# Transformer layer with prefill attention, paged decode, convolution branches, cross-attention and feed-forward

A Trainium2 kernel in Tile, and a series of changes to it. Each change is traced through the code, then its result is given.

The kernel keeps activations transposed, 512 prefill columns and 8 decode columns per tile, and multiplies them by weight tiles split into high and low `F32R` parts. Each product in PSUM is handed to a generator such as `post_q` or `post_v`, which later matmul tiles advance, so vector and scalar work runs beside the next product. The generator `decode`, advanced by `step`, fetches pages of cached keys into the five slots of tag `pg`, scores them against `qz`, keeps the scores in `Sd`, forms a softmax and multiplies its weights `Dt` by pages of cached values. Tile derives the data waits from the tiles that instructions read and write, while `issue_after`, `behind` and `high_priority` only shape the issue order.

## The kernel

This version passes the check below. Parts that the changes do not touch are left out, as marked.

~~~python
from contextlib import ExitStack, nullcontext
import numpy as np
import concourse.bass as bass
import concourse.tile as tile
from concourse import mybir
from concourse._compat import with_exitstack
F32 = mybir.dt.float32
F32R = mybir.dt.float32r
I32 = mybir.dt.int32
AF = mybir.ActivationFunctionType
ALU = mybir.AluOpType
AX = mybir.AxisListType
PSUM = bass.MemoryType.PSUM
P = 128
D = 1024
NT = 520
NP = 512
NS = 8
H2 = 260
KT = 8
EPS = 1e-6
PARTS = 4
AHEAD = 60
WB = [3, 3, 3]
LA = 3
HLB = 37
CR = "k0 k1 q0 q1 q2 q3 k2 v0 v1 k3 v2 v3"
ZS = [0, 0, 0, 1, 0, 1, 1, 1, 1, 1, 1, 1, 1, 1, 1, 1, 0, 1, 1, 1, 0, 1, 1, 0, 1, 0]
WARM = 2
# ... lines 30 to 32 left out
SQ = 4
TB = 10
SLOPES = [2.0 ** (-2.0 * (i + 1)) for i in range(4)]
ZQ, ZK, ZV, ZBX, ZBB, ZBC, ZCA, ZCG, ZDU, ZDV, ZG = 0, 4, 8, 12, 14, 16, 18, 20, 22, 24, 26
# ... lines 37 to 39 left out
COL = {}
# ... lines 41 to 44 left out
NCOL = _o
_cn = [("ident", 128), ("ones", 128), ("blk", 128), ("tril", 128), ("dbias", 512), ("sel", 32), ("xsel", 32),
       ("ext", 32), ("doff", 4), ("lama", 1), ("lamb", 1)]
CC = {}
# ... lines 49 to 52 left out
NCC = _o
NC1 = CC["tril"][0]
def constants():
    c = np.zeros((P, NCC), np.float32)
    def put(n, v):
        c[:, CC[n][0]:CC[n][1]] = v
# ... lines 59 to 64 left out
    put("dbias", -sl[:, None] * (512 - np.arange(512))[None, :])
    put("doff", -sl[:, None] * 512.0 * (3 - np.arange(4))[None, :])
    r = p % 32
    col = np.arange(32)
    put("sel", ((r[:, None] // 2) == col[None, :] // 4) & ((p[:, None] // 32) == col[None, :] % 4))
    xs, xh = col // 4, col % 4
    put("xsel", p[:, None] == (32 * (xs % 4) + 4 * (xs // 4) + xh)[None, :])
# ... lines 72 to 75 left out
    q, k = p[:, None], np.arange(512)[None, :] - 384
    bias = np.stack([np.where(q >= k, -s * (q - k), -1e30) for s in SLOPES], 1).astype(np.float32)
    return c, np.ascontiguousarray(bias)
@with_exitstack
def layer(ctx: ExitStack, tc: tile.TileContext, I: dict, O: dict):
    nc = tc.nc
    V, S, PE, SP, GP = nc.vector, nc.scalar, nc.tensor, nc.sync, nc.gpsimd
    cst = ctx.enter_context(tc.tile_pool(name="cst", bufs=1))
    wp = ctx.enter_context(tc.tile_pool(name="wp", bufs=2))
    hp = ctx.enter_context(tc.tile_pool(name="hp", bufs=1))
    tp = ctx.enter_context(tc.tile_pool(name="tp", bufs=1))
    sp = ctx.enter_context(tc.tile_pool(name="sp", bufs=1))
    pg = ctx.enter_context(tc.tile_pool(name="pg", bufs=2, space=PSUM))
    pm = ctx.enter_context(tc.tile_pool(name="pm", bufs=3, space=PSUM))
    pd = ctx.enter_context(tc.tile_pool(name="pd", bufs=1, space=PSUM))
    def gtile():
        return pg.tile([P, 2, 512], F32, tag="g", name="g")
    def mtile():
        return pm.tile([P, 512], F32, tag="m", name="m")
    def dtile():
        return pd.tile([P, 512], F32, tag="d", name="d")
    def T(dt=F32, n=NT, bufs=TB):
        return tp.tile([P, n], dt, tag="t", name="t", bufs=bufs)
    def HL(dt=F32R, shape=None):
        return hp.tile(shape or [P, NT], dt, tag="hl", name="hl", bufs=HLB)
    def pool(name, **kw):
        cm = tc.tile_pool(name=name, bufs=1, **kw)
        return cm, cm.__enter__()
    def SM(n=8):
        return sp.tile([P, n], F32, tag="s%d" % n, name="s", bufs=16 if n <= 8 else 6)
    def two(t):
        return t[:, 0:NT].rearrange("p (a b) -> p a b", a=2)
    def gv(ps):
        return ps[:, :, 0:H2]
    def f(t):
        return t.bitcast(F32)
    def hilo(src, hi, lo):
        S.copy(hi, src)
        V.tensor_tensor(out=lo, in0=src, in1=f(hi), op=ALU.subtract)
    def hilo_g(src, hi, lo, g):
        S.activation(hi, src, AF.Copy, scale=g)
        V.scalar_tensor_tensor(out=lo, in0=src, scalar=g, in1=f(hi), op0=ALU.mult, op1=ALU.subtract)
    crossed = [("wx" + x[0], int(x[1])) for x in CR.split()]
    zorder = [ZQ, ZQ + 1, ZQ + 2, ZQ + 3, ZK, ZV, ZK + 1, ZV + 1, ZBX, ZBC, ZBB, ZK + 2, ZV + 2, ZDV, ZDV + 1, ZK + 3, ZV + 3,
# ... lines 120 to 131 left out
    def weights(name, i):
        while len(ahead) < LA and order:
            ahead.append((order[-1], split_weights(*order.pop())))
        (n, j), w = ahead.pop(0)
        assert (n, j) == (name, i), (n, j, name, i)
        return w
    def split_weights(name, i):
        src = I[name][i]
        w = wp.tile([P, KT, P], F32, tag="w", name="w", bufs=WB[0])
        SP.dma_start(out=w, in_=src.rearrange("p (k c) -> p k c", k=KT))
        wh = wp.tile([P, KT, P], F32R, tag="wh", name="wh", bufs=WB[1])
        wl = wp.tile([P, KT, P], F32R, tag="wl", name="wl", bufs=WB[2])
        S.copy(wh, w)
        free.add(V.tensor_tensor(out=wl, in0=w, in1=f(wh), op=ALU.subtract).ins.name)
        return wh, wl
    def first_weights():
        j = order.pop()
        src = I[j[0]][j[1]].rearrange("p (k c) -> p k c", k=KT)
        w = wp.tile([P, KT, P], F32, tag="w", name="w", bufs=WB[0])
        wh = wp.tile([P, KT, P], F32R, tag="wh", name="wh", bufs=WB[1])
        wl = wp.tile([P, KT, P], F32R, tag="wl", name="wl", bufs=WB[2])
# ... lines 153 to 155 left out
        for sl in parts:
            SP.dma_start(out=w[:, sl], in_=src[:, sl])
            yield
        for sl in parts:
            tc.keep_in_program_order(S.copy(wh[:, sl], w[:, sl]))
            free.add(V.tensor_tensor(out=wl[:, sl], in0=w[:, sl], in1=f(wh)[:, sl], op=ALU.subtract).ins.name)
            yield
    free, evac = set(), [None, 0]
    def pin():
        traced = nc.cur_bb.bb.instructions
        if evac[0] is not None:
            for i in traced[evac[1]:]:
                if i.engine == evac[0].engine and i.name not in free and i is not evac[0]:
                    tc.add_manual_dep(i, evac[0].name, mybir.DependencyInfo(
                        mybir.DependencyClass.NoSync, mybir.DependencyReason.DATA), reason="pin")
        evac[1] = len(traced)
    PE_last = [None]
    def mm3(outs, wh, wl, xh, xl, first, last):
        for n, (w, x) in enumerate(((wh, xh), (wh, xl), (wl, xh))):
            for o, sl in outs:
                m = PE.matmul(o, lhsT=w, rhs=x[sl], start=first and n == 0, stop=last and n == 2)
        return m
    A0 = (slice(None), slice(0, H2))
    A1 = (slice(None), slice(H2, NT))
    def banks(ps):
        return [p[:, 0:H2] for p in ps] if isinstance(ps, list) else [ps[:, i, 0:H2] for i in range(2)]
    def gemm(ps, W, xs, first=True, last=True, k0=0, apart=False):
        wh, wl = W
        outs = [(p, sl) for p, sl in zip(banks(ps), (A0, A1))]
        for o in [outs[:1], outs[1:]] if apart else [outs]:
            for i, (xh, xl) in enumerate(xs):
                PE_last[0] = mm3(o, wh[:, k0 + i], wl[:, k0 + i], xh, xl, first and i == 0, last and i == len(xs) - 1)
    def colsum(mat, srcs):
        out = []
        for sl in (slice(0, H2), slice(H2, NT)):
            ps = mtile()
            for i, s in enumerate(srcs):
                PE.matmul(ps[:, 0:H2], lhsT=mat, rhs=s[:, sl], start=i == 0, stop=i == len(srcs) - 1)
            out.append((ps[:, 0:H2], sl))
        return out
    def rsqrt(src, n, v, y, a):
        for i, sl in src:
            S.activation(v[:, sl], i, AF.Identity, scale=-1.0 / n, bias=NEPS)
        with tc.issue_after(tables[-1].ins):
            S.activation(y, v, AF.Ln, scale=-1.0)
        S.activation(y, y, AF.Exp, scale=-0.5, bias=LNHALF)
        S.activation(a, y, AF.Square, scale=2.0)
        V.tensor_tensor(out=a, in0=a, in1=v, op=ALU.mult)
        V.scalar_tensor_tensor(out=v, in0=a, scalar=3.0, in1=y, op0=ALU.add, op1=ALU.mult)
    little = cst.tile([P, 2], F32, name="little")
    NEPS, LNHALF = little[:, 0:1], little[:, 1:2]
# ... lines 207 to 209 left out
    def lnexp():
        tables.append(tc.keep_in_program_order(S.preload_act_table_set("natural_log_exp_and_others")))
    def rstd(mat, srcs, n, y, v=None):
        v, a = v if v is not None else T(), T()
        rsqrt(colsum(mat, srcs), n, v, y, a[:, 0:NT])
        return v
    cc = cst.tile([P, NCC], F32, name="cc")
    cols = cst.tile([P, NCOL], F32, name="cols")
    wsT = cst.tile([P, 4, P], F32, name="wsT")
    bsr = cst.tile([P, 2, P], F32, name="bsr")
    stb = cst.tile([P, 2, NS, 2], F32, name="stb")
    stc = cst.tile([P, 2, NS, 30], F32, name="stc")
    pt = cst.tile([1, 128], I32, name="pt")
    def cv(n):
        return cc[:, CC[n][0]:CC[n][1]]
    def col(n, i=0):
        return cols[:, COL[n] + i:COL[n] + i + 1]
    ident, ones, blk = cv("ident"), cv("ones"), cv("blk")
    SP.dma_start(out=cols[:, 0:8], in_=I["cols"][:, 0:8])
    lnexp()
# ... lines 230 to 232 left out
    for i in range(WARM):
        PE.matmul(ps, lhsT=idle[:, 0:P], rhs=idle[:, 0:512], start=True, stop=True)
    xr, xs = [HL(F32) for k in range(KT)], [(HL(), HL()) for k in range(KT)]
    first = [first_weights() for i in range(2)]
# ... lines 237 to 246 left out
    acc = tp.tile([P, NT], F32, tag="ss", name="ss", bufs=1)
    def squared(k):
        tc.keep_in_program_order(S.activation(acc if k == 0 else xr[k], xr[k], AF.Square))
        if k % SQ:
            V.tensor_tensor(out=squares[-1], in0=squares[-1], in1=xr[k], op=ALU.add)
        else:
            squares.append(xr[k] if k else acc)
    squares = []
    for k in range(KT):
        (hi, lo), g = xs[k], col("gmix", k)
        for sl in halves if k == 0 else [slice(0, NT)]:
            tc.keep_in_program_order(S.activation(hi[:, sl], xr[k][:, sl], AF.Copy, scale=g))
            V.scalar_tensor_tensor(out=lo[:, sl], in0=xr[k][:, sl], scalar=g, in1=f(hi)[:, sl], op0=ALU.mult, op1=ALU.subtract)
            if k % 2 == 0 and sl.start == 0:
                next(first[0])
# ... lines 262 to 267 left out
    def Rtile():
        return tp.tile([P, NT], F32, tag="R", name="R", bufs=1)
    lam = cst.tile([P, 8], F32, name="lamc")
    LAM, LAMROW = lam[:, 4:5], lam[:, 5:6]
    sc = cst.tile([P, 4], F32, name="sc")
    def parameters():
        lamt, lp = T()[:, 0:256], T()[:, 0:128]
        SP.dma_start(out=pt, in_=I["pt"])
        SP.dma_start(out=lamt, in_=I["lam"])
        SP.dma_start(out=cc[:, NC1:], in_=I["cc"][:, NC1:])
# ... lines 278 to 282 left out
        V.tensor_tensor(out=lp[:, 64:128], in0=lamt[:, 128:192], in1=lamt[:, 192:256], op=ALU.mult)
        V.tensor_reduce(out=lam[:, 0:2], in_=lp.rearrange("p (a b) -> p a b", a=2), axis=AX.X, op=ALU.add)
        S.activation(lam[:, 2:4], lam[:, 0:2], AF.Exp)
        V.tensor_tensor(out=lam[:, 4:5], in0=lam[:, 2:3], in1=lam[:, 3:4], op=ALU.subtract)
        V.tensor_scalar(out=lam[:, 4:5], in0=lam[:, 4:5], scalar1=0.2, scalar2=None, op0=ALU.add)
        V.tensor_tensor(out=lam[:, 5:6], in0=lam[:, 4:5], in1=cv("lamb"), op=ALU.mult)
        V.tensor_tensor(out=lam[:, 5:6], in0=lam[:, 5:6], in1=cv("lama"), op=ALU.add)
        V.tensor_scalar(out=sc[:, 0:1], in0=col("gq"), scalar1=0.125, scalar2=None, op0=ALU.mult)
        V.tensor_scalar(out=sc[:, 1:2], in0=col("gsub"), scalar1=0.8, scalar2=None, op0=ALU.mult)
        V.tensor_scalar(out=sc[:, 2:3], in0=col("gxq"), scalar1=128.0 ** -0.5, scalar2=None, op0=ALU.mult)
        V.tensor_tensor(out=wsT, in0=wsT, in1=cv("tril").rearrange("p (o t) -> p o t", o=1).broadcast_to([P, 4, P]), op=ALU.mult)
    pending, flows, fresh = [], [], [False]
    def behind():
        return tc.issue_after(PE_last[0].ins)
    def onward(ps):
        with tc.high_priority(offset=AHEAD), behind():
            return [p for p in ps if next(p, True) is None]
    def advance():
        fresh[0] = False
        new = pending[-1]
        pin()
        n = len(nc.cur_bb.bb.instructions)
        with tc.high_priority(offset=AHEAD):
            alive = next(new, True) is None
            evac[0] = next((i for i in nc.cur_bb.bb.instructions[n:] if i.engine == mybir.EngineType.DVE), evac[0])
        pending[:] = onward(pending[:-1]) + [new] * alive
        flows[:] = onward(flows)
    def go():
        if fresh[0]:
            advance()
        else:
            pending[:] = onward(pending)
            flows[:] = onward(flows)
    def flush():
        while fresh[0] or pending or flows:
            go()
    def take(post):
        if fresh[0]:
            advance()
        pending.append(post)
        fresh[0] = True
    def run(name, i, src, post, steps=0, k0=0, W=None, apart=False):
        ps = [mtile(), mtile()] if apart else gtile()
        W = W or weights(name, i)
        gemm(ps, W, src, k0=k0, apart=apart)
        take(post(ps))
        step(steps)
        return W
    def pair(names, src, posts):
        ps = [gtile() for n in names]
        Ws = [weights(*n) for n in names]
        for k in range(KT):
            for p, (wh, wl) in zip(ps, Ws):
                gemm(p, (wh[:, k:], wl[:, k:]), src[k:k + 1], first=k == 0, last=k == KT - 1)
        for p, post in zip(ps, posts):
            take(post(p))
    def ztile(i, post, steps=0):
        run("win", i, xs, post, steps)
    def zmul(ps, Rt, out=None):
        t = out if out is not None else T()
        V.tensor_tensor(out=two(t), in0=gv(ps), in1=two(Rt), op=ALU.mult)
        return t
    def square(z):
        sq = T()
        S.activation(sq, z, AF.Square)
        return sq
    def headnorm(z, sq, mat, n, g):
        y = rstd(mat, [sq], n, sq)
        V.scalar_tensor_tensor(out=z, in0=z, scalar=g, in1=y, op0=ALU.mult, op1=ALU.mult)
        return z
    dpc, dp = pool("dp")
    cpc, cp = pool("cp")
    ac, ap_ = pool("ap")
    bias = ap_.tile([P, 4, 512], F32, name="bias")
    qz = dp.tile([P, NS * 4 * 32], F32, tag="qz", name="qz")
    qkz = dp.tile([P, 4, 32], F32, tag="qkz", name="qkz")
    GP.memset(qz, 0.0)
    GP.memset(qkz, 0.0)
    vnew = dp.tile([P, 4, NS], F32, tag="vnew", name="vnew")
    qnew = dp.tile([P, 4, NS], F32, tag="qnew", name="qnew")
    ao = []
    last = []
    def fetch(dst, src, i):
        with tc.issue_after(last[-1].ins) if last else nullcontext():
            pid = SP.value_load(pt[0:1, i:i + 1], min_val=0, max_val=159)
        last.append(SP.dma_start(out=dst, in_=src[bass.ds(pid, 1)].rearrange("o p f -> p o f")))
    def pages():
        return dp.tile([P, 4, 512], F32, tag="pg", name="pg", bufs=5)
    exps = []
    def decode():
        Sd = dp.tile([P, 2048], F32, tag="pg", name="Sd", bufs=5)
        sd = dp.tile([P, 40], F32, tag="sd", name="sd")
        def loadk(n):
            kp = pages()
            for j in range(4):
                fetch(kp[:, j:j + 1], I["kc"], (n % NS) * 16 + 4 * (n // NS) + j)
            return kp
        def loadv(n):
            vp = pages()
            for i in range(4):
                fetch(vp[:, i:i + 1], I["vc"], (4 * (n // 16) + i) * 16 + n % 16)
            return vp
        held = [loadk(0), loadk(1)]
        yield
        held += [loadk(2), loadk(3)]
        yield
        for v in range(16):
            g, s0 = v // 4, 2 * (v % 4)
            if s0 == 0:
                ps = dtile()
            kps = [held.pop(0) for _ in range(2)]
            with behind():
                for s, kp in zip((s0, s0 + 1), kps):
                    for h in range(4):
                        PE.matmul(ps[32 * h:32 * h + 32, :], lhsT=qz[:, s * 128 + 32 * h:s * 128 + 32 * h + 32],
                                  rhs=kp[:, :, h * P:h * P + P], start=s == 0, stop=s == NS - 1)
            if s0 == NS - 2:
                V.tensor_tensor_reduce(out=Sd[:, 512 * g:512 * g + 512], in0=ps, in1=cv("dbias"), scale=1.0,
                                       scalar=-3e38, op0=ALU.add, op1=ALU.max, accum_out=sd[:, g:g + 1])
            for i in range(2 * v + 4, 2 * v + 6):
                held.append(loadk(i) if i < 32 else loadv(i - 32))
            yield
        pn = mtile()
        for h in range(4):
            PE.matmul(pn[32 * h:32 * h + 32, 0:2], lhsT=qkz[:, h, :], rhs=ones[:, 0:2], start=True, stop=True)
        V.tensor_copy(sd[:, 4:5], pn[:, 0:1])
        V.tensor_tensor(out=sd[:, 0:4], in0=sd[:, 0:4], in1=cv("doff"), op=ALU.add)
        V.tensor_reduce(out=sd[:, 5:6], in_=sd[:, 0:5], axis=AX.X, op=ALU.max)
        V.tensor_scalar(out=sd[:, 8:12], in0=cv("doff"), scalar1=sd[:, 5:6], scalar2=None, op0=ALU.subtract)
        V.tensor_tensor(out=sd[:, 12:13], in0=sd[:, 4:5], in1=sd[:, 5:6], op=ALU.subtract)
        for g in range(4):
            sl = Sd[:, 512 * g:512 * g + 512]
            S.activation(sl, sl, AF.Exp, bias=sd[:, 8 + g:9 + g], accum_out=sd[:, 16 + g:17 + g])
        exps.append(S.activation(sd[:, 20:21], sd[:, 12:13], AF.Exp))
        yield
        V.tensor_reduce(out=sd[:, 21:22], in_=sd[:, 16:21], axis=AX.X, op=ALU.add)
        V.reciprocal(sd[:, 22:23], sd[:, 21:22])
        V.tensor_tensor(out=sd[:, 22:23], in0=sd[:, 22:23], in1=LAMROW, op=ALU.mult)
        C = dp.tile([P, 32], F32, tag="C", name="C")
        V.tensor_scalar(out=C, in0=cv("sel"), scalar1=sd[:, 22:23], scalar2=None, op0=ALU.mult)
        pb = T()
        V.tensor_copy(pb[:, 0:P], sd[:, 20:21].broadcast_to([P, P]))
        yield
        ps = mtile()
        Dt = dp.tile([P, 16, 32], F32, tag="Dt", name="Dt")
        dn = dp.tile([P, 32], F32, tag="dn", name="dn")
        with behind():
            for q in range(16):
                PE.matmul(ps[:, 32 * q:32 * q + 32], lhsT=Sd[:, q * P:(q + 1) * P], rhs=C, start=True, stop=True)
        S.copy(Dt, ps.rearrange("p (a b) -> p a b", b=32))
        ps = mtile()
        with behind():
            PE.matmul(ps[:, 0:32], lhsT=pb[:, 0:P], rhs=C, start=True, stop=True)
        V.tensor_copy(dn, ps[:, 0:32])
        held.append(loadv(4))
        yield
        os_ = []
        for v in range(16):
            if v % 8 == 0:
                ps = dtile()
            vps = [held.pop(0) for _ in range(2)]
            with behind():
                for n, vp in zip((2 * v % 16, 2 * v % 16 + 1), vps):
                    for i in range(4):
                        PE.matmul(ps[32 * i:32 * i + 32, :], lhsT=Dt[:, n, :], rhs=vp[:, i, :], start=n == 0, stop=n == 15)
            if v % 8 == 7:
                ot = T()
                S.copy(ot[:, 0:512], ps)
                os_.append(ot)
            for i in range(2 * v + 5, 2 * v + 7):
                if i < 32:
                    held.append(loadv(i))
            yield
        ps = mtile()
        pe = ps[:, 0:32].rearrange("p (h s) -> p h s", h=4)
        ext = cv("ext").rearrange("p (r h i) -> p r h i", r=2, h=4)
        for h in range(4):
            for r in range(2):
                PE.matmul(pe[:, h, 4 * r:4 * r + 4], lhsT=os_[r][:, h * P:(h + 1) * P], rhs=ext[:, r, h, :], start=True, stop=True)
        o = dp.tile([P, 4, NS], F32, tag="o", name="o")
        V.tensor_tensor(out=o, in0=vnew, in1=dn.rearrange("p (s h) -> p h s", h=4), op=ALU.mult)
        V.tensor_tensor(out=o, in0=o, in1=pe, op=ALU.add)
        of = o.rearrange("p h s -> p (h s)")
        sq, v, a = SM(32), SM(32), SM(32)
        S.activation(sq, of, AF.Square)
        ps = mtile()
        PE.matmul(ps[:, 0:32], lhsT=ones, rhs=sq, start=True, stop=True)
        rsqrt([(ps[:, 0:32], slice(0, 32))], 128, v, sq, a)
        V.scalar_tensor_tensor(out=of, in0=of, scalar=sc[:, 1:2], in1=v, op0=ALU.mult, op1=ALU.mult)
        for h in range(4):
            hilo(o[:, h], ao[h][0][:, NP:NT], ao[h][1][:, NP:NT])
        yield
    dec = decode()
    def step(n=1):
        for _ in range(n):
            next(dec, None)
    def scores(h, qts):
        (qh, ql), (kh, kl) = qhl[h], khl[h]
        banks = [mtile(), mtile()]
        r = []
        for i, qt in enumerate(qts):
            n = P * (qt + 1)
            qs = slice(qt * P, qt * P + P)
            ps = [t[:, 256 * i:256 * i + n] for t in banks]
            for m, (a, b) in enumerate(((qh, kh), (qh, kl), (ql, kh))):
                for j in range(2):
                    rows = slice(64 * j, 64 * j + 64)
                    PE.matmul(ps[j], lhsT=a[rows, qs], rhs=b[rows, 0:n], start=m == 0, stop=m == 2)
            r.append((h, qt, ps))
        return [(h, qt, difference(h, qt, ps)) for h, qt, ps in r]
    def difference(h, qt, ps):
        n = P * (qt + 1)
        st = SM(8)
        pj = []
        for j in range(2):
            e = T()
            V.tensor_tensor_reduce(out=e[:, 0:n], in0=ps[j], in1=bias[:, h, 384 - qt * P:512], scale=1.0,
                                   scalar=-3e38, op0=ALU.add, op1=ALU.max, accum_out=st[:, j:j + 1])
            pj.append(e)
        V.tensor_scalar(out=st[:, 2:4], in0=st[:, 0:2], scalar1=-1.0, scalar2=None, op0=ALU.mult)
        for j in range(2):
            S.activation(pj[j][:, 0:n], pj[j][:, 0:n], AF.Exp, bias=st[:, 2 + j:3 + j], accum_out=st[:, 4 + j:5 + j])
        V.reciprocal(st[:, 6:8], st[:, 4:6])
        V.tensor_tensor(out=st[:, 7:8], in0=st[:, 7:8], in1=LAM, op=ALU.mult)
        S.activation(pj[1][:, 0:n], pj[1][:, 0:n], AF.Copy, scale=st[:, 7:8])
        V.scalar_tensor_tensor(out=pj[0][:, 0:n], in0=pj[0][:, 0:n], scalar=st[:, 6:7], in1=pj[1][:, 0:n], op0=ALU.mult,
                               op1=ALU.subtract)
        return pj[0]
    dhl = []
    def turned(h, qt, d):
        if qt % 2 == 0:
            dhl[:] = [ap_.tile([P, 4, 256], F32R, tag=t, name=t, bufs=1) for t in ("dh", "dl")]
        dh, dl = dhl
        n = P * (qt + 1)
        q = slice(qt % 2 * P, qt % 2 * P + P)
        ps = mtile()
        for k in range(qt + 1):
            PE.transpose(out=ps[:, k * P:(k + 1) * P], in_=d[:, k * P:(k + 1) * P], identity=ident)
        src = ps[:, 0:n].rearrange("p (k q) -> p k q", q=P)
        S.copy(dh[:, 0:qt + 1, q], src)
        V.tensor_tensor(out=dl[:, 0:qt + 1, q], in0=src, in1=f(dh)[:, 0:qt + 1, q], op=ALU.subtract)
        return values(h, qt // 2, dh, dl) if qt % 2 else None
    def values(h, pr, dh, dl):
        nk = 2 * pr + 2
        vh, vl = (t[:, 0:NP].rearrange("p (k e) -> p k e", k=4) for t in vhl[h])
        ps = mtile()
        for k in range(nk):
            q0 = P if k == nk - 1 else 0
            for m, (l, r) in enumerate(((vh, dh), (vh, dl), (vl, dh))):
                PE.matmul(ps[:, q0:256], lhsT=l[:, k], rhs=r[:, k, q0:256], start=k == 0 and m == 0,
                          stop=k == nk - 1 and m == 2)
        o, sq = T(), T()
# ... lines 535 to 537 left out
        ps = mtile()
        PE.matmul(ps[:, 0:256], lhsT=ones, rhs=sq[:, 0:256], start=True, stop=True)
        v, a = T(), T()
        rsqrt([(ps[:, 0:256], slice(0, 256))], 128, v[:, 0:256], sq[:, 0:256], a[:, 0:256])
# ... lines 542 to 544 left out
        if pr == 0:
            ao.append((HL(), HL()))
        hilo(o[:, 0:256], ao[h][0][:, cs], ao[h][1][:, cs])
    def attention():
        d, pv, norm = [], None, None
        for h, qts in [(h, q) for h in range(4) for q in ((0, 1), (2,), (3,))] + 3 * [(0, ())]:
            while len(vhl) <= h:
                yield
            s = scores(h, qts) if qts else []
            if norm:
                next(norm, None)
            norm, pv = pv, None
            if norm:
                next(norm)
            for x in d:
                pv = turned(*x)
            d = s
            yield
    qhl, khl, vhl = [], [], []
    R = Rtile()
    def post_q(h):
        def post(ps):
            if h < 2:
                z = T()
                S.copy(two(z), gv(ps))
                yield
                V.tensor_tensor(out=z, in0=z, in1=R, op=ALU.mult)
            else:
                z = zmul(ps, R)
            sq = square(z)
            yield
            qn = headnorm(z, sq, blk, 64, sc[:, 0:1])
            hi, lo = HL(), HL()
            hilo(qn[:, 0:NP], hi[:, 0:NP], lo[:, 0:NP])
            qhl.append((hi, lo))
            V.tensor_copy(qnew[:, h], qn[:, NP:NT])
            for j in range(2):
                r = slice(64 * j, 64 * j + 64)
                o = 32 * h + j
                V.tensor_copy(qz[r, o:o + 7 * 130 + 1:130], qn[r, NP:NT])
        return post
    def post_k(h):
        def post(ps):
            z = zmul(ps, R)
            sq = square(z)
            yield
            kn = headnorm(z, sq, blk, 64, col("gk"))
            SP.dma_start(out=O["kT"][h], in_=kn)
            kh, kl = HL(), HL()
            hilo(kn[:, 0:NP], kh[:, 0:NP], kl[:, 0:NP])
            khl.append((kh, kl))
            t8 = SM(8)
            V.tensor_tensor(out=t8, in0=qnew[:, h], in1=kn[:, NP:NT], op=ALU.mult)
            for j in range(2):
                rows = slice(64 * j, 64 * j + 64)
                V.tensor_copy(qkz[rows, h, j:16:2], t8[rows])
        return post
    def post_v(h):
        def post(ps):
            v = zmul(ps, R)
            yield
            SP.dma_start(out=O["vT"][h], in_=v)
            V.tensor_copy(vnew[:, h], v[:, NP:NT])
            pv = mtile()
            for k in range(4):
                PE.transpose(out=pv[:, k * P:(k + 1) * P], in_=v[:, k * P:(k + 1) * P], identity=ident)
            vh, vl = HL(), HL()
            hilo(pv, vh[:, 0:NP], vl[:, 0:NP])
            vhl.append((vh, vl))
        return post
    bo = []
    def branch_b(c):
        t = []
        def post_x(ps):
            t.append(zmul(ps, R))
            yield
        def post_c(ps):
            tb = zmul(ps, R)
            yield
            u = cp.tile([P, 2 + NT], F32, tag="ub", name="ub")
            V.memset(u[:, 0:2], 0.0)
            V.tensor_tensor(out=u[:, 2:2 + NT], in0=tb, in1=t[0], op=ALU.mult)
            SP.dma_start(out=O["cbp"][c], in_=u[:, NP:NP + 2])
            us = u[:, 2 + NP:2 + NT]
            nb = cp.tile([P, NS, 2], F32, tag="nb", name="nb")
# ... lines 630 to 643 left out
        def post_b(ps):
            tg = zmul(ps, R)
            yield
            V.tensor_tensor(out=t[1], in0=t[1], in1=tg, op=ALU.mult)
            hi, lo = HL(), HL()
            hilo(t[1], hi, lo)
            bo.append((hi, lo))
# ... lines 651 to 661 left out
    def convstep(n):
        for _ in range(n):
            for t in conv:
                next(t, None)
    def branch_c_in(c):
        gate = []
        def post_g(ps):
            g = zmul(ps, R)
            yield
            sigmoid(g, g)
            gate.append(g)
        def post_a(ps):
            a = zmul(ps, R)
            yield
            u = cp.tile([P, 30 + NT], F32, tag="uc", name="uc", bufs=2)
# ... lines 677 to 680 left out
            n30 = cp.tile([P, NS, 30], F32, tag="n30", name="n30")
# ... lines 682 to 688 left out
            def taps():
                for k in range(1, 31):
                    V.scalar_tensor_tensor(out=y[:, 0:NP], in0=u[:, k:k + NP], scalar=cw[:, k:k + 1], in1=y[:, 0:NP],
                                           op0=ALU.mult, op1=ALU.add)
                    yield
            conv.append(taps())
            m = cp.tile([P, NS, 30], F32, tag="m30", name="m30")
            V.tensor_tensor(out=m, in0=stc[:, c],
                            in1=cw[:, 0:30].rearrange("p (o k) -> p o k", o=1).broadcast_to([P, NS, 30]), op=ALU.mult)
            ys = y[:, NP:NT]
            V.tensor_reduce(out=ys, in_=m, axis=AX.X, op=ALU.add)
            V.scalar_tensor_tensor(out=ys, in0=us, scalar=cw[:, 30:31], in1=ys, op0=ALU.mult, op1=ALU.add)
            V.tensor_scalar(out=ys, in0=ys, scalar1=col("cb", c), scalar2=None, op0=ALU.add)
            yc.append(y)
        return post_g, post_a
    def sigmoid(y, x, scale=1.0):
        S.activation(y, x, AF.Sigmoid, scale=scale)
        lnexp()
    def gelu(z):
        a = T()
        S.activation(a, z, AF.Square)
        V.tensor_scalar(out=a, in0=a, scalar1=0.044715, scalar2=1.0, op0=ALU.mult, op1=ALU.add)
        V.tensor_tensor(out=a, in0=a, in1=z, op=ALU.mult)
        sigmoid(a, a, 2.0 * (2.0 / np.pi) ** 0.5)
        V.tensor_tensor(out=z, in0=z, in1=a, op=ALU.mult)
    dv, du, do, dn_ = [], [], [], []
    def post_dv(c):
        def post(ps):
            t = zmul(ps, R, HL(F32))
            yield
            gelu(t)
            dv.append(t)
            convstep(1)
        return post
    def branch_d():
        sq = center(dv, colsum(ones, dv))
        yield
        r = rstd(ones, sq, 256, sq[0])
        for c in range(2):
            t = dv[c]
# ... lines 729 to 732 left out
        for c in range(2):
            ps = mtile()
            for n in range(4):
                PE.transpose(out=ps[:, n * P:(n + 1) * P], in_=dv[c][:, n * P:(n + 1) * P], identity=ident)
            dnat = T()
            S.copy(dnat[:, 0:NP], ps)
            dn_.append(dnat)
        yield
        for c in range(2):
            t = du[c]
            ps = mtile()
            for n in range(4):
                for g in range(2):
                    PE.matmul(ps[64 * g:64 * g + 64, n * P:(n + 1) * P],
                              lhsT=dn_[c][:, n * P + 64 * g:n * P + 64 * g + 64], rhs=wsT[:, 2 * c + g, :], start=True,
                              stop=True)
            s = T()
            V.tensor_tensor(out=s[:, 0:NP].rearrange("p (n t) -> p n t", n=4), in0=ps.rearrange("p (n t) -> p n t", n=4),
                            in1=bsr[:, c:c + 1, :].broadcast_to([P, 4, P]), op=ALU.add)
            V.tensor_scalar(out=s[:, NP:NT], in0=dv[c][:, NP:NT], scalar1=col("ws0", c), scalar2=col("bs0", c),
                            op0=ALU.mult, op1=ALU.add)
# ... lines 754 to 759 left out
        def post(ps):
            t = zmul(ps, R, HL(F32))
            yield
            gelu(t)
            du.append(t)
            convstep(1)
            if c == 1:
                flows.append(branch_d())
# ... lines 768 to 776 left out
    pair([("win", z) for z in zorder[:2]], xs, [posts[z] for z in zorder[:2]])
    with tc.high_priority(offset=AHEAD), behind():
        rstd(ones, squares, D, T(), R)
    for n, z in enumerate(zorder):
        if n == 3:
            with ExitStack() as late:
                for e in (mybir.EngineType.DVE, mybir.EngineType.Activation, mybir.EngineType.SP):
                    late.enter_context(tc.issue_after(next(i for i in reversed(nc.cur_bb.bb.instructions) if i.engine == e)))
                parameters()
                SP.dma_start(out=bias, in_=I["bias"])
        if n > 1:
            ztile(z, posts[z], ZS[n])
    def branch_c():
        convstep(31)
        lnexp()
        sq = center(yc, colsum(ones, yc))
        yield
        r = rstd(ones, sq, 256, sq[0])
        for c in range(2):
            t = yc[c]
# ... lines 797 to 807 left out
    def gated(i, c):
        gate = []
        def post_g(ps):
            g = zmul(ps, R)
            with tc.issue_after(exps[-1].ins) if exps else nullcontext():
                S.activation(g, g, AF.Sigmoid)
            gate.append(g)
            yield
            if i != 2:
                convstep(1 + c % 2)
        def post_y(ps):
            g = gate[0]
            if i == 1:
                merged[c] = mpool[0][1].tile([P, NT], F32, tag="mg", name="mg", bufs=8)
# ... lines 822 to 828 left out
    def post_g0(c):
        def post(ps):
            G0[c] = zmul(ps, R, HL(F32))
            S.activation(G0[c], G0[c], AF.Sigmoid)
            yield
        return post
# ... lines 835 to 861 left out
    def post_ya(c):
        def post(ps):
            V.tensor_tensor(out=two(G0[c]), in0=gv(ps), in1=two(G0[c]), op=ALU.mult)
            yield
            V.tensor_tensor(out=merged[c], in0=merged[c], in1=G0[c], op=ALU.add)
            hilo(merged[c], *mhl[c])
        return post
# ... lines 869 to 876 left out
    def HB(dt=F32R):
        return h2.tile([P, NT], dt, tag="hb", name="hb", bufs=25)
    ms = []
    Rm = h2.tile([P, 256], F32, name="Rm")
    Rc = cst.tile([P, 4], F32, name="Rc")
    def memory():
# ... lines 883 to 898 left out
        S.copy(total[:, 0:256], acc[:, 0:256])
        PE.matmul(ps[:, 0:256], lhsT=ones, rhs=acc[:, 0:256], start=True, stop=True)
        rsqrt([(ps[:, 0:256], slice(0, 256))], D, Rm, acc[:, 0:256], a[:, 0:256])
        ps = mtile()
        for b in range(2):
            PE.matmul(ps[:, 2 * b:2 * b + 2], lhsT=total[:, b * P:b * P + P], rhs=ones[:, 0:2], start=True, stop=True)
        rsqrt([(ps[:, 0:4], slice(0, 4))], D, Rc, SM(4), SM(4))
    ready = set()
    def post_mk(h):
        def post(ps):
            t, sq = T(), T()
            V.tensor_tensor(out=t[:, 0:256], in0=ps[:, 0, 0:256], in1=Rm, op=ALU.mult)
            S.activation(sq[:, 0:256], t[:, 0:256], AF.Square)
            yield
            ps = mtile()
            PE.matmul(ps[:, 0:256], lhsT=ones, rhs=sq[:, 0:256], start=True, stop=True)
            v, a = T(), T()
            rsqrt([(ps[:, 0:256], slice(0, 256))], 128, v[:, 0:256], sq[:, 0:256], a[:, 0:256])
            V.scalar_tensor_tensor(out=t[:, 0:256], in0=t[:, 0:256], scalar=col("gxk"), in1=v[:, 0:256], op0=ALU.mult,
                                   op1=ALU.mult)
            SP.dma_start(out=O["mkT"][h], in_=t[:, 0:256])
            hilo(t[:, 0:256], mk[h][:, 0:256], mk[h][:, 256:512])
            ready.add(h)
# ... lines 922 to 949 left out
    def memtile(name, h, post):
        ps = gtile()
        wh, wl = weights(name, h)
        for k in range(KT):
            PE_last[0] = mm3([(ps[:, 0, 0:256], (slice(None), slice(0, 256)))], wh[:, k], wl[:, k], ms[k][0], ms[k][1],
                             k == 0, k == KT - 1)
        take(post(ps))
# ... lines 957 to 971 left out
    acc = tp.tile([P, NT], F32, tag="ss", name="ss", bufs=1)
    x1s = [None] * KT
    def post_o(c):
        if c >= 4:
            x1[c] = HB(F32)
            GP.dma_start(out=x1[c], in_=I["xT"][c])
        def post(ps):
            x1[c], x1s[c] = yield from residual(c, ps, x1[c], acc, col("gx", c))
        return post
    for c in range(KT):
        run("wo", c, mhl, post_o(c))
    xz = h2.tile([P, 4, NS * 32], F32, name="xz")
# ... lines 984 to 988 left out
        def post(ps):
            z = zmul(ps, Rx)
            sq = square(z)
            kps = []
            for r in range(2):
                for b in range(2):
                    kp = HL(F32)
                    SP.dma_start(out=kp[:, 0:512], in_=I["cmk"][h, r, b])
                    kps.append(kp)
            if h == 3:
                for i in range(16):
                    vp = HL(F32)
                    SP.dma_start(out=vp[:, 0:512], in_=I["cmv"][i // 8, i // 4 % 2, i % 4])
                    vps.append(vp)
            yield
            qn = headnorm(z, sq, ones, 128, sc[:, 2:3])
            for r in range(2):
                o = 132 * r + h
                V.tensor_copy(xz[:, h, o:o + 97:32], qn[:, NP + 4 * r:NP + 4 * r + 4])
            hi, lo = HL(), HL()
            hilo(qn[:, 0:NP], hi[:, 0:NP], lo[:, 0:NP])
            qx.append((hi, lo))
            yield
            for r in range(2):
                for i in range(4):
                    PE.matmul(pss[32 * i:32 * i + 32, 0:256], lhsT=xz[:, h, (4 * r + i) * 32:(4 * r + i) * 32 + 32],
                              rhs=kps[2 * r + i // 2][:, (i % 2) * 256:(i % 2) * 256 + 256], start=h == 0 and r == 0,
                              stop=h == 3 and r == 1)
            if h == 3:
                flows.append(samples())
            flows.append(cross(h))
        return post
    xo = []
    def out(h):
        if not xo:
            xo.extend((HL(), HL()) for _ in range(4))
        return xo[h]
    def samples():
# ... lines 1027 to 1032 left out
        C = h2.tile([P, 32], F32, tag="C", name="C")
# ... lines 1034 to 1116 left out
    acc = tp.tile([P, NT], F32, tag="ss", name="ss", bufs=1)
    def post_xo(c):
        def post(ps):
            x2[c], x2s[c] = yield from residual(c, ps, x1[c], acc, col("gffn", c))
        return post
# ... lines 1122 to 1124 left out
    GR = 4
# ... lines 1126 to 1129 left out
        def post(ps):
            if g == 0 and i == 0:
                y = rstd(ones, [acc], D, T())
                S.activation(Rf, y, AF.Square)
            r = T()
            S.activation(two(r), gv(ps), AF.Relu)
            V.tensor_tensor(out=r, in0=r, in1=r, op=ALU.mult)
            hi, lo = (HL(), HL()) if i < 5 else (HB(), HB())
            hilo(r, hi, lo)
            ups[g].append((hi, lo))
            yield
        return post
    def post_down(g, c):
        def post(ps):
            t = part[c]
            if g == 0:
                t = part[c] = HB(F32)
                S.copy(two(t), gv(ps))
            elif g < GR - 1:
                V.tensor_tensor(out=two(t), in0=gv(ps), in1=two(t), op=ALU.add)
            else:
                for p, sl in zip(banks(ps), halves):
                    y = T()[:, 0:H2]
                    V.tensor_tensor(out=y, in0=p, in1=Rf[:, sl], op=ALU.mult)
                    V.tensor_tensor(out=t[:, sl], in0=t[:, sl], in1=y, op=ALU.add)
                    if c == KT - 1:
                        SP.dma_start(out=O["yT"][c][:, sl], in_=t[:, sl])
                if c < KT - 1:
                    SP.dma_start(out=O["yT"][c], in_=t)
            yield
            if g == GR - 2:
                V.tensor_tensor(out=t, in0=t, in1=Rf, op=ALU.mult)
                V.tensor_tensor(out=t, in0=t, in1=x2[c], op=ALU.add)
# ... lines 1163 to 1171 left out
_OUT = {"yT": (8, P, NT), "kT": (4, P, NT), "vT": (4, P, NT), "cbp": (2, P, 2), "ccp": (2, P, 30), "mkT": (4, P, 256),
        "mv": (2, P, 512), "cbs": (2, P, NS, 2), "ccs": (2, P, NS, 30), "dvs": (2, P, NS)}
def pack(inp):
    g = {k: np.asarray(v) for k, v in inp.items()}
    def tiles(w, ct, kt):
        return w.reshape(kt, P, ct, P).transpose(2, 1, 0, 3).reshape(ct, P, kt * P)
# ... lines 1178 to 1182 left out
    def multi(w, kt, n):
        t = tiles(w, 8, kt)
        return t.reshape(8 // n, n, P, kt * P).transpose(0, 2, 1, 3).reshape(8 // n, P, 1024)
# ... lines 1186 to 1199 left out
    def c8(n):
        v = g[n][0]
        return v.reshape(-1, P).T
    def dup(n):
        return np.tile(g[n][0], 2)[:, None]
# ... lines 1205 to 1212 left out
    a["lam"] = np.tile(g["a_lam"][0].reshape(1, 256), (P, 1))
# ... lines 1214 to 1222 left out
    def rows(t, n=None):
        return np.ascontiguousarray(t)
# ... lines 1225 to 1232 left out
def build(nc, arrays):
    I, O = {}, {}
    for n, x in arrays.items():
        I[n] = nc.dram_tensor("in_" + n, x.shape, mybir.dt.from_np(x.dtype), kind="ExternalInput").ap()
    for n, s in _OUT.items():
        O[n] = nc.dram_tensor("out_" + n, s, F32, kind="ExternalOutput").ap()
    with tile.TileContext(nc) as tc:
        layer(tc, I, O)
# ... lines 1241 to 1249 left out
~~~

## The check

Each version is built for the chip and then run in the instruction-level simulator with its race detector on. The run must end, and the outputs must be finite and agree with the reference within bounds. A version can fail by a data race (a PSUM bank conflict among them), a semaphore race, a deadlock, NaN or inf, wrong values, a read of memory that it has not written, or a refusal by the build. The simulator fills memory that was never written with NaN and refuses most reads of bytes that still belong to an earlier tile. Tile gives a tile its slot at its first write; tiles of one tag take their slots in the order in which the code first writes them, while other ready work may be reordered; a deadlock over slots is found when the kernel is built.

## Change 1, to the kernel above

~~~diff
--- before.py
+++ after.py
@@ -364,8 +364,8 @@
     last = []
     def fetch(dst, src, i):
         with tc.issue_after(last[-1].ins) if last else nullcontext():
-            pid = SP.value_load(pt[0:1, i:i + 1], min_val=0, max_val=159)
-        last.append(SP.dma_start(out=dst, in_=src[bass.ds(pid, 1)].rearrange("o p f -> p o f")))
+            pid = GP.value_load(pt[0:1, i:i + 1], min_val=0, max_val=159)
+        last.append(GP.dma_start(out=dst, in_=src[bass.ds(pid, 1)].rearrange("o p f -> p o f")))
     def pages():
         return dp.tile([P, 4, 512], F32, tag="pg", name="pg", bufs=5)
     exps = []
@@ -391,7 +391,7 @@
             if s0 == 0:
                 ps = dtile()
             kps = [held.pop(0) for _ in range(2)]
-            with behind():
+            with tc.high_priority(offset=4 * AHEAD), behind():
                 for s, kp in zip((s0, s0 + 1), kps):
                     for h in range(4):
                         PE.matmul(ps[32 * h:32 * h + 32, :], lhsT=qz[:, s * 128 + 32 * h:s * 128 + 32 * h + 32],
@@ -399,6 +399,9 @@
             if s0 == NS - 2:
                 V.tensor_tensor_reduce(out=Sd[:, 512 * g:512 * g + 512], in0=ps, in1=cv("dbias"), scale=1.0,
                                        scalar=-3e38, op0=ALU.add, op1=ALU.max, accum_out=sd[:, g:g + 1])
+                V.tensor_scalar(out=sd[:, 8 + g:9 + g], in0=sd[:, g:g + 1], scalar1=-1.0, scalar2=None, op0=ALU.mult)
+                sl = Sd[:, 512 * g:512 * g + 512]
+                S.activation(sl, sl, AF.Exp, bias=sd[:, 8 + g:9 + g], accum_out=sd[:, 16 + g:17 + g])
             for i in range(2 * v + 4, 2 * v + 6):
                 held.append(loadk(i) if i < 32 else loadv(i - 32))
             yield
@@ -407,32 +410,29 @@
             PE.matmul(pn[32 * h:32 * h + 32, 0:2], lhsT=qkz[:, h, :], rhs=ones[:, 0:2], start=True, stop=True)
         V.tensor_copy(sd[:, 4:5], pn[:, 0:1])
         V.tensor_tensor(out=sd[:, 0:4], in0=sd[:, 0:4], in1=cv("doff"), op=ALU.add)
-        V.tensor_reduce(out=sd[:, 5:6], in_=sd[:, 0:5], axis=AX.X, op=ALU.max)
-        V.tensor_scalar(out=sd[:, 8:12], in0=cv("doff"), scalar1=sd[:, 5:6], scalar2=None, op0=ALU.subtract)
-        V.tensor_tensor(out=sd[:, 12:13], in0=sd[:, 4:5], in1=sd[:, 5:6], op=ALU.subtract)
-        for g in range(4):
-            sl = Sd[:, 512 * g:512 * g + 512]
-            S.activation(sl, sl, AF.Exp, bias=sd[:, 8 + g:9 + g], accum_out=sd[:, 16 + g:17 + g])
-        exps.append(S.activation(sd[:, 20:21], sd[:, 12:13], AF.Exp))
-        yield
+        V.tensor_reduce(out=sd[:, 5:6], in_=sd[:, 0:5], axis=AX.X, op=ALU.max, negate=True)
+        exps.append(S.activation(sd[:, 24:29], sd[:, 0:5], AF.Exp, bias=sd[:, 5:6]))
+        yield
+        V.tensor_tensor(out=sd[:, 16:20], in0=sd[:, 16:20], in1=sd[:, 24:28], op=ALU.mult)
+        V.tensor_copy(sd[:, 20:21], sd[:, 28:29])
         V.tensor_reduce(out=sd[:, 21:22], in_=sd[:, 16:21], axis=AX.X, op=ALU.add)
         V.reciprocal(sd[:, 22:23], sd[:, 21:22])
         V.tensor_tensor(out=sd[:, 22:23], in0=sd[:, 22:23], in1=LAMROW, op=ALU.mult)
-        C = dp.tile([P, 32], F32, tag="C", name="C")
-        V.tensor_scalar(out=C, in0=cv("sel"), scalar1=sd[:, 22:23], scalar2=None, op0=ALU.mult)
-        pb = T()
-        V.tensor_copy(pb[:, 0:P], sd[:, 20:21].broadcast_to([P, P]))
+        V.tensor_scalar(out=sd[:, 32:37], in0=sd[:, 24:29], scalar1=sd[:, 22:23], scalar2=None, op0=ALU.mult)
+        C = dp.tile([P, 5, 32], F32, tag="C", name="C")
+        for g in range(5):
+            V.tensor_scalar(out=C[:, g], in0=cv("sel"), scalar1=sd[:, 32 + g:33 + g], scalar2=None, op0=ALU.mult)
         yield
         ps = mtile()
         Dt = dp.tile([P, 16, 32], F32, tag="Dt", name="Dt")
         dn = dp.tile([P, 32], F32, tag="dn", name="dn")
         with behind():
             for q in range(16):
-                PE.matmul(ps[:, 32 * q:32 * q + 32], lhsT=Sd[:, q * P:(q + 1) * P], rhs=C, start=True, stop=True)
+                PE.matmul(ps[:, 32 * q:32 * q + 32], lhsT=Sd[:, q * P:(q + 1) * P], rhs=C[:, q // 4], start=True, stop=True)
         S.copy(Dt, ps.rearrange("p (a b) -> p a b", b=32))
         ps = mtile()
         with behind():
-            PE.matmul(ps[:, 0:32], lhsT=pb[:, 0:P], rhs=C, start=True, stop=True)
+            PE.matmul(ps[:, 0:32], lhsT=ones, rhs=C[:, 4], start=True, stop=True)
         V.tensor_copy(dn, ps[:, 0:32])
         held.append(loadv(4))
         yield
@@ -441,7 +441,7 @@
             if v % 8 == 0:
                 ps = dtile()
             vps = [held.pop(0) for _ in range(2)]
-            with behind():
+            with tc.high_priority(offset=4 * AHEAD), behind():
                 for n, vp in zip((2 * v % 16, 2 * v % 16 + 1), vps):
                     for i in range(4):
                         PE.matmul(ps[32 * i:32 * i + 32, :], lhsT=Dt[:, n, :], rhs=vp[:, i, :], start=n == 0, stop=n == 15)
@@ -477,9 +477,13 @@
         for _ in range(n):
             next(dec, None)
     def scores(h, qts):
-        (qh, ql), (kh, kl) = qhl[h], khl[h]
         banks = [mtile(), mtile()]
         r = []
+        with tc.issue_after(turning[0].ins):
+            matmuls(h, qts, banks, r)
+        return [(h, qt, difference(h, qt, ps)) for h, qt, ps in r]
+    def matmuls(h, qts, banks, r):
+        (qh, ql), (kh, kl) = qhl[h], khl[h]
         for i, qt in enumerate(qts):
             n = P * (qt + 1)
             qs = slice(qt * P, qt * P + P)
@@ -489,7 +493,6 @@
                     rows = slice(64 * j, 64 * j + 64)
                     PE.matmul(ps[j], lhsT=a[rows, qs], rhs=b[rows, 0:n], start=m == 0, stop=m == 2)
             r.append((h, qt, ps))
-        return [(h, qt, difference(h, qt, ps)) for h, qt, ps in r]
     def difference(h, qt, ps):
         n = P * (qt + 1)
         st = SM(8)
@@ -560,7 +563,7 @@
                 pv = turned(*x)
             d = s
             yield
-    qhl, khl, vhl = [], [], []
+    qhl, khl, vhl, turning = [], [], [], [None]
     R = Rtile()
     def post_q(h):
         def post(ps):
@@ -607,7 +610,7 @@
             V.tensor_copy(vnew[:, h], v[:, NP:NT])
             pv = mtile()
             for k in range(4):
-                PE.transpose(out=pv[:, k * P:(k + 1) * P], in_=v[:, k * P:(k + 1) * P], identity=ident)
+                turning[0] = PE.transpose(out=pv[:, k * P:(k + 1) * P], in_=v[:, k * P:(k + 1) * P], identity=ident)
             vh, vl = HL(), HL()
             hilo(pv, vh[:, 0:NP], vl[:, 0:NP])
             vhl.append((vh, vl))
~~~

The change moves the page fetches to the GpSimd queue, raises decode matmul priority, exponentiates `Sd` per group with factors folded into a five-slice `C`, and issues `scores` matmuls after `turning[0]`. Two things are to be checked: whether `sd[:, 24:29]` and `C` bring all groups and the new token to one maximum, and whether the `turning[0]` edges and `pg` slot waits form no cycle.

The `tensor_tensor_reduce` leaves m_g, a maximum without `doff`, in `sd[:, g:g + 1]`. The new Exp turns the slice into exp(score - m_g) and sums it into `sd[:, 16 + g:17 + g]`. After four groups `cv("doff")` is added to `sd[:, 0:4]`, `negate=True` puts -M into `sd[:, 5:6]`, and `sd[:, 24:29]` becomes exp(m_g + doff_g - M), with exp(new - M) in column 28. These factors scale the sums and, through `sd[:, 32:37]`, the slices of `C`. A group holds 512 = 4 × 128 columns, so `C[:, q // 4]` meets its own group, and `C[:, 4]` serves the new token. All stand on M.

`scores` runs after `while len(vhl) <= h`, and `vhl.append((vh, vl))` follows the transposes that set `turning[0]`, so its edge points to earlier code. Each key step reads two pages in matmuls before it fetches two, so four pages and `Sd` fill the five `pg` slots. `loadv(4)` stands after the `Dt` matmuls, the last readers of `Sd`. All these waits point backwards, and no circle closes.

Verdict: it passes the check.

Result: the version passed the check.

## Change 2, to the kernel above

~~~diff
--- before.py
+++ after.py
@@ -399,6 +399,9 @@
             if s0 == NS - 2:
                 V.tensor_tensor_reduce(out=Sd[:, 512 * g:512 * g + 512], in0=ps, in1=cv("dbias"), scale=1.0,
                                        scalar=-3e38, op0=ALU.add, op1=ALU.max, accum_out=sd[:, g:g + 1])
+                V.tensor_scalar(out=sd[:, 8 + g:9 + g], in0=sd[:, g:g + 1], scalar1=-1.0, scalar2=None, op0=ALU.mult)
+                sl = Sd[:, 512 * g:512 * g + 512]
+                S.activation(sl, sl, AF.Exp, bias=sd[:, 8 + g:9 + g], accum_out=sd[:, 16 + g:17 + g])
             for i in range(2 * v + 4, 2 * v + 6):
                 held.append(loadk(i) if i < 32 else loadv(i - 32))
             yield
~~~

The change adds, after each group's `tensor_tensor_reduce` in `decode`, a negated maximum in `sd[:, 8 + g:9 + g]` and an in-place Exp of that slice of `Sd`. Two things are to be checked: whether each `Sd` slice is exponentiated exactly once before it serves as `lhsT`, and whether the `sd[:, 16:21]` sums and the `Sd` weights share one maximum.

For each group the added `S.activation(sl, sl, AF.Exp, ...)` replaces the biased scores in `Sd[:, 512 * g:512 * g + 512]` by x = exp(score - m_g), which lies between 0 and 1. The loop `for g in range(4):` that follows the global maximum is still in the code. It takes the same slice as its input and writes exp(x + doff_g - M), with the bias from `sd[:, 8:12]`. Tile runs the two in-place passes in code order, so every slice is exponentiated twice before `lhsT=Sd[:, q * P:(q + 1) * P]` reads it.

The added lines leave `sd[:, 0:4]` alone, so M is still the true maximum. The second pass overwrites the sums in `sd[:, 16:20]`, and `sd[:, 20:21]` is exp(new - M), so sums and weights do share M. They share it over the wrong numbers: within a group x spans at most 1, so no weight exceeds another by more than a factor of 2.72, whatever the scores. The almost flat averages enter columns `NP:NT` of `ao`, and the decode result is wrong.

Verdict: it gives wrong values.

Result: the version gave wrong values.

~~~text
output 0 (1, 512, 1024): relative error 2.251e-06 (under 2e-2 is asked for); farthest at (0, 418, 492): 0.19771385192871094 for 0.19783377647399902
output 1 (8, 1, 1024): relative error 7.378e-01 (under 2e-2 is asked for); farthest at (1, 0, 32): 18.10434913635254 for -6.558617115020752
output 2 (1, 1, 512, 4, 128): relative error 5.919e-07 (under 2e-2 is asked for); farthest at (0, 0, 134, 0, 2): 2.228505849838257 for 2.2285001277923584
output 3 (1, 1, 512, 4, 128): relative error 5.945e-07 (under 2e-2 is asked for); farthest at (0, 0, 125, 0, 39): 2.3300671577453613 for 2.330061197280884
output 4 (1, 1, 2, 256): relative error 7.846e-07 (under 2e-2 is asked for); farthest at (0, 0, 0, 32): 2.3325812816619873 for 2.3325750827789307
[cut]
~~~

## Change 3, on top of change 1

~~~diff
--- before.py
+++ after.py
@@ -364,8 +364,8 @@
     last = []
     def fetch(dst, src, i):
         with tc.issue_after(last[-1].ins) if last else nullcontext():
-            pid = GP.value_load(pt[0:1, i:i + 1], min_val=0, max_val=159)
-        last.append(GP.dma_start(out=dst, in_=src[bass.ds(pid, 1)].rearrange("o p f -> p o f")))
+            pid = SP.value_load(pt[0:1, i:i + 1], min_val=0, max_val=159)
+        last.append(SP.dma_start(out=dst, in_=src[bass.ds(pid, 1)].rearrange("o p f -> p o f")))
     def pages():
         return dp.tile([P, 4, 512], F32, tag="pg", name="pg", bufs=5)
     exps = []
@@ -477,13 +477,9 @@
         for _ in range(n):
             next(dec, None)
     def scores(h, qts):
+        (qh, ql), (kh, kl) = qhl[h], khl[h]
         banks = [mtile(), mtile()]
         r = []
-        with tc.issue_after(turning[0].ins):
-            matmuls(h, qts, banks, r)
-        return [(h, qt, difference(h, qt, ps)) for h, qt, ps in r]
-    def matmuls(h, qts, banks, r):
-        (qh, ql), (kh, kl) = qhl[h], khl[h]
         for i, qt in enumerate(qts):
             n = P * (qt + 1)
             qs = slice(qt * P, qt * P + P)
@@ -493,6 +489,7 @@
                     rows = slice(64 * j, 64 * j + 64)
                     PE.matmul(ps[j], lhsT=a[rows, qs], rhs=b[rows, 0:n], start=m == 0, stop=m == 2)
             r.append((h, qt, ps))
+        return [(h, qt, difference(h, qt, ps)) for h, qt, ps in r]
     def difference(h, qt, ps):
         n = P * (qt + 1)
         st = SM(8)
@@ -563,7 +560,7 @@
                 pv = turned(*x)
             d = s
             yield
-    qhl, khl, vhl, turning = [], [], [], [None]
+    qhl, khl, vhl = [], [], []
     R = Rtile()
     def post_q(h):
         def post(ps):
@@ -610,7 +607,7 @@
             V.tensor_copy(vnew[:, h], v[:, NP:NT])
             pv = mtile()
             for k in range(4):
-                turning[0] = PE.transpose(out=pv[:, k * P:(k + 1) * P], in_=v[:, k * P:(k + 1) * P], identity=ident)
+                PE.transpose(out=pv[:, k * P:(k + 1) * P], in_=v[:, k * P:(k + 1) * P], identity=ident)
             vh, vl = HL(), HL()
             hilo(pv, vh[:, 0:NP], vl[:, 0:NP])
             vhl.append((vh, vl))
~~~

The change returns the page fetches to the SP queue and drops `turning` with the `issue_after` around the `scores` matmuls, keeping the per-group Exp and raised priority. Two things are to be checked: whether the SP fetches waiting on `pg` slots form no cycle with other SP transfers, and whether `scores` matmuls and the `post_v` transposes take their `mtile()` slots without a cycle.

In the key loop `held` starts with four pages. Each step pops two, reads them in matmuls, and only then calls `loadk` or `loadv` twice, so four pages and `Sd` occupy the five `pg` slots. `loadv(4)` stands after the `Dt` matmuls, the last readers of `Sd`, and from there five pages are held, two being read before two are fetched. The page matmuls need pages fetched earlier, `qz` or `Dt`, and through `behind()` a `gemm` whose weight transfers stand earlier too. Tile places an instruction after those it depends on, so a fetch does not enter the SP queue ahead of a transfer that the release of its slot needs.

`scores` takes two of the three `mtile()` slots, and its `difference` calls read both before it returns. `post_v` takes one, written by four transposes and read by `hilo(pv, ...)` in the same stretch of code. `vhl.append((vh, vl))` precedes `scores` of that head, so the transposes write their slot first. Without `turning` the matmuls still wait for `qhl` and `khl` as data, and every slot wait points to readers already traced.

Verdict: it passes the check.

Result: the version passed the check.

## Change 4, to the kernel above

~~~diff
--- before.py
+++ after.py
@@ -364,8 +364,8 @@
     last = []
     def fetch(dst, src, i):
         with tc.issue_after(last[-1].ins) if last else nullcontext():
-            pid = SP.value_load(pt[0:1, i:i + 1], min_val=0, max_val=159)
-        last.append(SP.dma_start(out=dst, in_=src[bass.ds(pid, 1)].rearrange("o p f -> p o f")))
+            pid = GP.value_load(pt[0:1, i:i + 1], min_val=0, max_val=159)
+        last.append(GP.dma_start(out=dst, in_=src[bass.ds(pid, 1)].rearrange("o p f -> p o f")))
     def pages():
         return dp.tile([P, 4, 512], F32, tag="pg", name="pg", bufs=5)
     exps = []
@@ -391,7 +391,7 @@
             if s0 == 0:
                 ps = dtile()
             kps = [held.pop(0) for _ in range(2)]
-            with behind():
+            with tc.high_priority(offset=4 * AHEAD), behind():
                 for s, kp in zip((s0, s0 + 1), kps):
                     for h in range(4):
                         PE.matmul(ps[32 * h:32 * h + 32, :], lhsT=qz[:, s * 128 + 32 * h:s * 128 + 32 * h + 32],
@@ -441,7 +441,7 @@
             if v % 8 == 0:
                 ps = dtile()
             vps = [held.pop(0) for _ in range(2)]
-            with behind():
+            with tc.high_priority(offset=4 * AHEAD), behind():
                 for n, vp in zip((2 * v % 16, 2 * v % 16 + 1), vps):
                     for i in range(4):
                         PE.matmul(ps[32 * i:32 * i + 32, :], lhsT=Dt[:, n, :], rhs=vp[:, i, :], start=n == 0, stop=n == 15)
~~~

The change moves `value_load` and `dma_start` in `fetch` from SP to GpSimd and raises the priority of the two page matmul loops in `decode`. Two things are to be checked: whether each `pg` slot is refilled only after its matmuls have read it, with no cycle of waits, and whether the GpSimd `value_load` reads `pt` only after its SP transfer has landed.

`held` begins with four pages, and each key step pops two, reads them in matmuls and then fetches two. `Sd` gets a slot of the same tag at its first write, so four pages and `Sd` make five, the value of `bufs`. `held.append(loadv(4))` follows the `Dt` matmuls that end `Sd`, and each value step again reads two pages before fetching up to two. A slot passes on after its readers, and those readers stand earlier in the code than the fetch that refills it. Their other waits point to earlier code as well, so no circle arises. The offset of 4 × 60 = 240 only chooses among ready matmuls.

`SP.dma_start(out=pt, in_=I["pt"])` is in `parameters()`, called at `n == 3` before `ztile`. The entries of `ZS` before index 3 are 0, so the first `step` and its `value_load` come after that call. Tile sees SP write `pt` and GpSimd read it, and makes the load wait for the transfer's full count. As the Trainium skill (DMA: Bandwidth & Descriptors) states, the full 16 means that all data has landed.

Verdict: it passes the check.

Result: the version passed the check.

## Change 5, on top of change 3

~~~diff
--- before.py
+++ after.py
@@ -364,8 +364,8 @@
     last = []
     def fetch(dst, src, i):
         with tc.issue_after(last[-1].ins) if last else nullcontext():
-            pid = SP.value_load(pt[0:1, i:i + 1], min_val=0, max_val=159)
-        last.append(SP.dma_start(out=dst, in_=src[bass.ds(pid, 1)].rearrange("o p f -> p o f")))
+            pid = GP.value_load(pt[0:1, i:i + 1], min_val=0, max_val=159)
+        last.append(GP.dma_start(out=dst, in_=src[bass.ds(pid, 1)].rearrange("o p f -> p o f")))
     def pages():
         return dp.tile([P, 4, 512], F32, tag="pg", name="pg", bufs=5)
     exps = []
@@ -399,9 +399,6 @@
             if s0 == NS - 2:
                 V.tensor_tensor_reduce(out=Sd[:, 512 * g:512 * g + 512], in0=ps, in1=cv("dbias"), scale=1.0,
                                        scalar=-3e38, op0=ALU.add, op1=ALU.max, accum_out=sd[:, g:g + 1])
-                V.tensor_scalar(out=sd[:, 8 + g:9 + g], in0=sd[:, g:g + 1], scalar1=-1.0, scalar2=None, op0=ALU.mult)
-                sl = Sd[:, 512 * g:512 * g + 512]
-                S.activation(sl, sl, AF.Exp, bias=sd[:, 8 + g:9 + g], accum_out=sd[:, 16 + g:17 + g])
             for i in range(2 * v + 4, 2 * v + 6):
                 held.append(loadk(i) if i < 32 else loadv(i - 32))
             yield
~~~

The change moves the page fetches to the GpSimd queue and removes the per-group negated maximum and Exp of `Sd` from the first page loop of `decode`. Two things are to be checked: whether `sd[:, 16:20]` is written before the multiplication by `sd[:, 24:28]` reads it, and whether `Sd` holds exponentials when the `Dt` matmuls take it as `lhsT`.

`sd` is local to `decode`. In this version its columns 0 to 3 come from `accum_out=sd[:, g:g + 1]`, column 4 from the copy of `pn`, column 5 from the `tensor_reduce` with `negate=True`, and columns 24 to 28 from the Exp of `sd[:, 0:5]`. The only writer of columns 16 to 19 ahead of the multiplication was `accum_out=sd[:, 16 + g:17 + g]` on the removed Exp. The next reader is kept: `V.tensor_tensor(out=sd[:, 16:20], in0=sd[:, 16:20], in1=sd[:, 24:28], op=ALU.mult)`. It takes as input four columns that no instruction has written.

`Sd` carries a second fault. After the `tensor_tensor_reduce` it holds biased scores, and nothing exponentiates them before `lhsT=Sd[:, q * P:(q + 1) * P]`, so `Dt` would be built from raw scores. That matmul is reached later, because its `rhs` is `C[:, q // 4]`, which needs `sd[:, 32:37]`, then `sd[:, 22:23]`, then the sum over `sd[:, 16:21]`, and so the multiplication. The read of unwritten `sd` columns therefore ends the run first.

Verdict: it reads memory that it has not written, or goes out of bounds.

Result: the version read memory that it had not written, or went out of bounds.

~~~text
RuntimeError: Attempt to read data for sbuf tensor sd_506 (id: 81) accessed memory that's uninitialized
~~~

## Change 6, on top of change 4

~~~diff
--- before.py
+++ after.py
@@ -391,7 +391,7 @@
             if s0 == 0:
                 ps = dtile()
             kps = [held.pop(0) for _ in range(2)]
-            with tc.high_priority(offset=4 * AHEAD), behind():
+            with behind():
                 for s, kp in zip((s0, s0 + 1), kps):
                     for h in range(4):
                         PE.matmul(ps[32 * h:32 * h + 32, :], lhsT=qz[:, s * 128 + 32 * h:s * 128 + 32 * h + 32],
@@ -441,7 +441,7 @@
             if v % 8 == 0:
                 ps = dtile()
             vps = [held.pop(0) for _ in range(2)]
-            with tc.high_priority(offset=4 * AHEAD), behind():
+            with behind():
                 for n, vp in zip((2 * v % 16, 2 * v % 16 + 1), vps):
                     for i in range(4):
                         PE.matmul(ps[32 * i:32 * i + 32, :], lhsT=Dt[:, n, :], rhs=vp[:, i, :], start=n == 0, stop=n == 15)
~~~

The change removes `tc.high_priority(offset=4 * AHEAD)` from both page matmul loops in `decode`, leaving `behind()` and the GpSimd fetches. Two things are to be checked: whether the GpSimd fetches and the matmuls that release `pg` slots form no cycle at the remaining priority, and whether the matmuls into each `dtile()` buffer accumulate in order and finish before it is read.

Each page takes four transfers, chained by `tc.issue_after(last[-1].ins)`. In the key loop step v reads pages 2v and 2v + 1 in matmuls and then fetches two more, so four pages and `Sd` fill the five `pg` slots. A fetch that waits for a slot waits for matmuls on pages fetched earlier in the same chain, and `behind()` ties those matmuls to a `gemm` already traced. `loadv(4)` follows the `Dt` matmuls, so the value loop has five slots and frees two before it fills two. Every wait leads backwards in the code, whichever ready matmul is chosen.

A `dtile()` is one bank of 512 floats in one slot. Per 32-row strip, keys accumulate from `start=s == 0` to `stop=s == NS - 1`, 8 matmuls, and values from `n == 0` to `n == 15`, 16 matmuls. The Trainium skill (PSUM — Partial Sum Buffer) limits a start's clearing to the quadrants it writes, so the four strips stay separate. Tile keeps the writes to one `dtile()` in code order. `tensor_tensor_reduce` and `S.copy(ot[:, 0:512], ps)` follow the last matmul, and the next `dtile()` waits for that read.

Verdict: it passes the check.

Result: the version passed the check.

## Change 7, on top of change 4

~~~diff
--- before.py
+++ after.py
@@ -407,14 +407,11 @@
             PE.matmul(pn[32 * h:32 * h + 32, 0:2], lhsT=qkz[:, h, :], rhs=ones[:, 0:2], start=True, stop=True)
         V.tensor_copy(sd[:, 4:5], pn[:, 0:1])
         V.tensor_tensor(out=sd[:, 0:4], in0=sd[:, 0:4], in1=cv("doff"), op=ALU.add)
-        V.tensor_reduce(out=sd[:, 5:6], in_=sd[:, 0:5], axis=AX.X, op=ALU.max)
-        V.tensor_scalar(out=sd[:, 8:12], in0=cv("doff"), scalar1=sd[:, 5:6], scalar2=None, op0=ALU.subtract)
-        V.tensor_tensor(out=sd[:, 12:13], in0=sd[:, 4:5], in1=sd[:, 5:6], op=ALU.subtract)
-        for g in range(4):
-            sl = Sd[:, 512 * g:512 * g + 512]
-            S.activation(sl, sl, AF.Exp, bias=sd[:, 8 + g:9 + g], accum_out=sd[:, 16 + g:17 + g])
-        exps.append(S.activation(sd[:, 20:21], sd[:, 12:13], AF.Exp))
-        yield
+        V.tensor_reduce(out=sd[:, 5:6], in_=sd[:, 0:5], axis=AX.X, op=ALU.max, negate=True)
+        exps.append(S.activation(sd[:, 24:29], sd[:, 0:5], AF.Exp, bias=sd[:, 5:6]))
+        yield
+        V.tensor_tensor(out=sd[:, 16:20], in0=sd[:, 16:20], in1=sd[:, 24:28], op=ALU.mult)
+        V.tensor_copy(sd[:, 20:21], sd[:, 28:29])
         V.tensor_reduce(out=sd[:, 21:22], in_=sd[:, 16:21], axis=AX.X, op=ALU.add)
         V.reciprocal(sd[:, 22:23], sd[:, 21:22])
         V.tensor_tensor(out=sd[:, 22:23], in0=sd[:, 22:23], in1=LAMROW, op=ALU.mult)
~~~

The change replaces the global-maximum Exp loop over `Sd` in `decode` with one Exp of `sd[:, 0:5]` into `sd[:, 24:29]` and a rescaling of `sd[:, 16:20]`. Two things are to be checked: whether `Sd` holds exponentials on one common maximum when it is multiplied by `C`, and whether `sd[:, 16:20]` is written before the rescaling reads it.

The `tensor_tensor_reduce` of each group writes biased scores into its slice of `Sd`. The loop that applied Exp to the four slices is removed, and no other line of `decode` exponentiates `Sd`. `C` is still one [P, 32] tile built from `sd[:, 22:23]`, without a factor per group. `Sd` would thus enter the `Dt` matmuls as raw scores on no maximum at all.

That loop also held `accum_out=sd[:, 16 + g:17 + g]`, the only writer of columns 16 to 19. Up to the new Exp, what remains writes columns 0 to 3, 4, 5 and, by that Exp, 24 to 28. After the `yield`, `V.tensor_tensor(out=sd[:, 16:20], in0=sd[:, 16:20], in1=sd[:, 24:28], op=ALU.mult)` reads columns 16 to 19 as its first input before anything has filled them. This fault is met before the one in `Sd`: the `Dt` matmuls need `C`, `C` needs `sd[:, 22:23]`, and that comes from the sum over `sd[:, 16:21]`, which waits for this multiplication. The run ends on the read of unwritten `sd`.

Verdict: it reads memory that it has not written, or goes out of bounds.

Result: the version read memory that it had not written, or went out of bounds.

~~~text
RuntimeError: Attempt to read data for sbuf tensor sd_506 (id: 81) accessed memory that's uninitialized
~~~
